# A change to a kernel

A Trainium2 kernel in raw Bass. Each change is traced through the code before it is run; then its result is given, and at the end why.

## The inputs

From the reference program:

~~~python
D_MODEL = 1024
BATCH = 1
SEQ = 256
DEPTH = 1
DEC_BATCH = 8
DEC_SEQ = 4
PAST_LEN = 1024
PAGE_SIZE = 128
SSD_HEADS = 16
SSD_HEAD_DIM = 64
SSD_INNER = SSD_HEADS * SSD_HEAD_DIM
SSD_GROUPS = 2
SSD_STATE = 128
SSD_CONV = 4
SSD_CHUNK = 128
CONV_DIM = SSD_INNER + 2 * SSD_GROUPS * SSD_STATE
ATT_HEADS = 8
ATT_HEAD_DIM = 64
ATT_WIDTH = ATT_HEADS * ATT_HEAD_DIM
DILATED_PATTERNS = ((128, 1), (512, 4), (2048, 16))
MAX_WINDOW = 2048
ATT_BLOCK = 128
MIX_WIDTH = SSD_INNER + ATT_WIDTH
IN_WIDTH = SSD_INNER + CONV_DIM + SSD_HEADS + 3 * ATT_WIDTH
N_EXPERTS = 32
TOP_K = 4
D_EXPERT = D_MODEL
SWIGLU_LIMIT = 7.0
SWIGLU_ALPHA = 1.702
MOE_BLOCK = 128
NORM_EPS = 1e-5
kernel_name = 'hymba_ssd_dilated_swa_moe_step'
_drawn_inputs = setup_inputs
def setup_inputs(seed: int = 0) -> dict:
    key = jax.random.key(seed)
    ks = jax.random.split(key, 24)
    f32 = jnp.float32
    buf = min(MAX_WINDOW, PAST_LEN)
    def nrm(k, shape, scale):
        return scale * jax.random.normal(k, shape, f32)
    dt0 = jnp.exp(jax.random.uniform(ks[7], (DEPTH, SSD_HEADS), f32, math.log(1e-3), math.log(1e-1)))
    return {
        'x_prompt': nrm(ks[0], (BATCH, SEQ, D_MODEL), 1.0),
        'x_sample': nrm(ks[1], (DEC_BATCH, DEC_SEQ, D_MODEL), 1.0),
        'state_conv': nrm(ks[2], (DEPTH, DEC_BATCH, SSD_CONV - 1, CONV_DIM), 1.0),
        'state_ssm': nrm(ks[3], (DEPTH, DEC_BATCH, SSD_HEADS, SSD_HEAD_DIM, SSD_STATE), 0.5),
        'cache_win_k': nrm(ks[4], (DEPTH, DEC_BATCH, buf, ATT_HEADS, ATT_HEAD_DIM), 1.0),
        'cache_win_v': nrm(ks[5], (DEPTH, DEC_BATCH, buf, ATT_HEADS, ATT_HEAD_DIM), 1.0),
        'norm_mix': 1.0 + nrm(ks[6], (DEPTH, D_MODEL), 0.02),
        'w_in': nrm(ks[8], (DEPTH, D_MODEL, IN_WIDTH), D_MODEL ** -0.5),
        'conv_w': nrm(ks[9], (DEPTH, SSD_CONV, CONV_DIM), SSD_CONV ** -0.5),
        'conv_b': nrm(ks[10], (DEPTH, CONV_DIM), 0.02),
        'dt_bias': dt0 + jnp.log(-jnp.expm1(-dt0)),
        'a_log': jnp.log(jax.random.uniform(ks[11], (DEPTH, SSD_HEADS), f32, 1.0, 16.0)),
        'd_skip': 1.0 + nrm(ks[12], (DEPTH, SSD_HEADS), 0.1),
        'ssd_norm': 1.0 + nrm(ks[13], (DEPTH, SSD_INNER), 0.02),
        'att_norm': 1.0 + nrm(ks[14], (DEPTH, ATT_WIDTH), 0.02),
        'w_out': nrm(ks[15], (DEPTH, MIX_WIDTH, D_MODEL), MIX_WIDTH ** -0.5),
        'norm_ffn': 1.0 + nrm(ks[16], (DEPTH, D_MODEL), 0.02),
        'router_w': nrm(ks[17], (DEPTH, D_MODEL, N_EXPERTS), D_MODEL ** -0.5),
        'router_b': nrm(ks[18], (DEPTH, N_EXPERTS), 0.01),
        'w1': nrm(ks[19], (DEPTH, N_EXPERTS, D_MODEL, 2 * D_EXPERT), D_MODEL ** -0.5),
        'b1': nrm(ks[20], (DEPTH, N_EXPERTS, 2 * D_EXPERT), 0.01),
        'w2': nrm(ks[21], (DEPTH, N_EXPERTS, D_EXPERT, D_MODEL), D_EXPERT ** -0.5),
        'b2': nrm(ks[22], (DEPTH, N_EXPERTS, D_MODEL), 0.01),
        'norm_final': 1.0 + nrm(ks[23], (D_MODEL,), 0.02),
    }
def setup_inputs(seed=0):
    import zlib
    import numpy as np
    out = dict(_drawn_inputs(seed))
    spreads = {}
    factors = {'b1': 8.0, 'b2': 8.0, 'norm_final': 2.903}
    for name, (base, spread) in spreads.items():
        noise = np.random.default_rng([zlib.crc32(name.encode()), seed]).standard_normal(out[name].shape)
        drawn = base * np.exp(spread * noise) if base else spread * noise
        out[name] = __import__('jax').numpy.asarray(drawn.astype(out[name].dtype))
    for name, factor in factors.items():
        out[name] = (out[name] * factor).astype(out[name].dtype)
    return out
~~~

## The kernel

This version passes the check below. Parts that the changes do not touch are left out, as marked.

~~~python
from contextlib import ExitStack
import numpy as np
import concourse.bass as bass
from concourse import mybir
F32 = mybir.dt.float32
BF16 = mybir.dt.bfloat16
I32 = mybir.dt.int32
U32 = mybir.dt.uint32
ALU = mybir.AluOpType
ACT = mybir.ActivationFunctionType
AX_X = mybir.AxisListType.X
P = 128
D = 1024
KT = D // P
SEQ = 256
DB, DT = 8, 4
NS = DB * DT
TOK = SEQ + NS
# ... lines 19 to 32 left out
F2 = 2 * D
# ... lines 34 to 100 left out
    own = (row_q[:, None, None] == 0) & ((tok[None, None, :] // DT) == np.arange(DB)[None, :, None])
# ... lines 102 to 205 left out
def hymba_step(nc, a, o):
    ctx = ExitStack()
    with ctx:
        sems = {}
        def sem(name):
            if name not in sems:
                sems[name] = ctx.enter_context(nc.semaphore(name))
            return sems[name]
        ring = ctx.enter_context(nc.sbuf_tensor("ring", [P, RING * SLOT], F32))
        WORDS = 28500
        own = ctx.enter_context(nc.sbuf_tensor("own", [P, WORDS], F32))
# ... lines 217 to 233 left out
        h = d3(take(3 * D), D)
        r_xn = take(3 * D)
        xn = d3(r_xn, D)
        xs = xn
        rstd_rows = [xn[0:ROWS[c], c, 0:P] for c in range(3)]
        rstd_cols = xn[:, 1, 512:512 + TOK]
        r_xnT = take(KT * TOK)
        xnT = d3(r_xnT, TOK)
# ... lines 242 to 263 left out
        stat = take(64)
# ... lines 265 to 299 left out
        Bm = r_xnT[:, 0:G * DB * N].rearrange("p (g b n) -> p g b n", g=G, b=DB)
        St = sub(r_v, 0, SSD)
        GM = sub(r_v, SSD, 2 * P)
        CTm = [sub(r_xnT, G * DB * N, DB * NS), sub(r_v, SSD + 2 * P, DB * NS)]
# ... lines 304 to 310 left out
        neg_max, row_sum, rsum = stat[:, 32:40], stat[:, 40:48], stat[:, 48:50]
        squares = sub(r_qk, 1024 + SSD, 256).bitcast(BF16)
        xT = d3(sub(r_z, F2 // 2, D), 2 * C)
        xg_nat = sub(r_z, F2 // 2 + D, D)
# ... lines 315 to 320 left out
        ysb = sub(r_v, 512, D)
# ... lines 322 to 325 left out
        nfin = sub(r_o, 0, D)
# ... lines 327 to 406 left out
        def _(sp):
# ... lines 408 to 412 left out
            for n, item in enumerate(ITEMS):
# ... lines 414 to 436 left out
                elif item[0] == "w_out":
                    dst, src = d3(slot(s), D), w_out[:, 2 * item[1]:2 * item[1] + 2, :]
# ... lines 439 to 445 left out
            sp.dma_start(d3(slot(w_out_slot(LAST_W_OUT)), D), w_out[:, 2 * LAST_W_OUT:2 * LAST_W_OUT + 2, :]).then_inc(sem(f"slot_full{w_out_slot(LAST_W_OUT)}"), 16)
# ... lines 447 to 471 left out
            sp.wait_ge(sem("y_final"), 1)
# ... lines 473 to 475 left out
        def _(pool):
            nc.gpsimd.memset(xbcP[:, :, 0:3], 0.0).then_inc(zeroed, 1)
            nc.gpsimd.memset(dts, 0.0).then_inc(zeroed, 1)
            nc.gpsimd.memset(stat[:, 60:61], EPS)
            nc.gpsimd.memset(stat[:, 0:24], 1.0).then_inc(zeroed, 1)
# ... lines 481 to 496 left out
                nc.gpsimd.tensor_tensor(d3(y[0:n, c, :], HP), x3, bvec[0:n, 32:48].unsqueeze(2).broadcast_to([n, H, HP]),
                                        ALU.mult).then_inc(sem("X_ready"), 1)
                pool.wait_ge(sem("X_ready"), 2 * c + 1)
                nc.gpsimd.tensor_tensor(x3, x3, dt[0:n, 16 * c:16 * c + 16].unsqueeze(2).broadcast_to([n, H, HP]),
                                        ALU.mult).then_inc(sem("X_ready"), 1)
            pool.wait_ge(sem("att_prompt_out"), 2)
            for i in range(18, len(NAT)):
                wait_nat_out(pool, i)
            nc.gpsimd.memset(r_xnT[:, 0:G * DB * N], 0.0).then_inc(sem("pad_zero"), 1)
            def decays_in(batch):
                c, hb = batch // 4, batch % 4
                n = ROWS[c]
                if batch >= 2:
                    pool.wait_ge(sem("seg_ps"), batch - 1)
                nc.gpsimd.tensor_tensor(
                    dAm[batch % 2].rearrange("p (h s) -> p h s", h=4)[0:n, :, 0:n],
                    gt(c).unsqueeze(1).broadcast_to([n, 4, n]),
                    dA[0:n, 16 * c + 4 * hb:16 * c + 4 * hb + 4].unsqueeze(2).broadcast_to([n, 4, n]),
                    ALU.mult).then_inc(sem("dAm_ready"), 1)
            def gated(c):
                n = ROWS[c]
                pool.wait_ge(sem("z_ready"), c + 1)
                pool.wait_ge(sem("yd_out"), c + 1)
                nc.gpsimd.tensor_tensor(y[0:n, c, :], y[0:n, c, :], z[0:n, c, :], ALU.mult).then_inc(sem("yz_ready"), 1)
            for c in range(3):
                n = ROWS[c]
                for hb in range(4):
                    decays_in(4 * c + hb)
                    if hb == 1 and c:
                        gated(c - 1)
                pool.wait_ge(sem("X_ready"), 2 * c + 2)
                pool.wait_ge(sem("ex_ready"), c + 1)
                if c == 2:
                    pool.wait_ge(sem("st_ps"), 1)
                    nc.gpsimd.memset(Xd[0], 0.0).then_inc(sem("pad_zero"), 1)
                    pool.wait_ge(sem("pad_zero"), 2)
                nc.gpsimd.tensor_tensor(d3(Xd[c % 2][0:n], HP), d3(xs[0:n, c, :], HP), ex[c % 2][0:n, 0:16].unsqueeze(2).broadcast_to([n, H, HP]),
                                        ALU.mult).then_inc(sem("Xd_ready"), 1)
            for g in range(G):
                nc.gpsimd.tensor_tensor(d3(CTm[g], NS), xbcT[:, 10 + g, SEQ:TOK].unsqueeze(1).broadcast_to([P, DB, NS]),
                                        d3(const("seq_cols"), NS), ALU.mult).then_inc(sem("CTm_ready"), 1)
            pool.wait_ge(sem("fin_out"), 16)
            nc.gpsimd.tensor_copy(d3(dAx[0:NS], HP), dA[0:NS, 32:48].unsqueeze(2).broadcast_to([NS, H, HP])).then_inc(sem("dAx_ready"), 1)
            for g in range(G):
                nc.gpsimd.tensor_tensor(Bm[0:NS, g], Bn[0:NS, 2, g * N:(g + 1) * N].unsqueeze(1).broadcast_to([NS, DB, N]),
                                        const("seq_of", NS).unsqueeze(2).broadcast_to([NS, DB, N]), ALU.mult).then_inc(sem("Bm_ready"), 1)
            pool.wait_ge(sem("decayed_act"), 1)
            pool.wait_ge(sem("stT_ps"), DB)
            for j in range(0, 8, 2):
                nc.gpsimd.tensor_tensor(state[:, :, j, :], state[:, :, j, :], edx[:, 8 * j:8 * j + 8].unsqueeze(2).broadcast_to([P, DB, N]),
                                        ALU.mult).then_inc(sem("decayed"), 1)
                if j == 0:
                    gated(2)
            pool.wait_ge(sem("mixT_ps"), len(MIX_TURNS))
            nc.gpsimd.memset(ysb, 0.0).then_inc(sem("ysb_ready"), 1)
            nc.gpsimd.memset(rt[:, 0:820], 0.0).then_inc(zeroed, 1)
            for part in range(3):
                pool.dma_start(b1s[NE * part:NE * part + NE, :], a["b1"][0]).then_inc(sem("b1_in"), 16)
            pool.wait_ge(sem("b1_in"), 48)
            pool.wait_ge(sem("ysb_ready"), 1)
            pool.dma_start(ysb[0:NE, :], a["b2"][0]).then_inc(sem("b1_in"), 16)
            pool.dma_start(nfin, a["norm_final"].partition_broadcast(P)).then_inc(sem("b1_in"), 16)
            b1_parts = sem("b1_parts")
            nc.gpsimd.tensor_copy(b1p[0:96], b1s[0:96]).then_inc(b1_parts, 1)
            pool.wait_ge(b1_parts, 1)
            nc.gpsimd.tensor_tensor(b1_rest[0:96], b1s[0:96], b1p[0:96], ALU.subtract).then_inc(b1_parts, 1)
            pool.wait_ge(b1_parts, 2)
            nc.gpsimd.tensor_copy(b1_mid[0:96], b1_rest[0:96]).then_inc(b1_parts, 1)
            pool.wait_ge(b1_parts, 3)
            nc.gpsimd.tensor_tensor(b1s[64:96], b1_rest[64:96], b1_mid[64:96], ALU.subtract).then_inc(b1_parts, 1)
            nc.gpsimd.tensor_copy(b1p[32:64], b1_mid[32:64]).then_inc(b1_parts, 1)
            pool.wait_ge(b1_parts, 5)
            nc.gpsimd.tensor_copy(b1p[64:96], b1s[64:96]).then_inc(b1_parts, 1)
            pool.wait_ge(b1_parts, 6)
            nc.gpsimd.memset(GT, 0.0).then_inc(sem("moe_free"), 1)
            pool.wait_ge(sem("kv_out"), 64)
            pool.wait_ge(sem("conv_out"), 16 * (DB + 1))
            pool.wait_ge(sem("fin_out"), 16)
            pool.wait_ge(sem("ssm_s_out"), 16 * 8)
            pool.wait_ge(sem("b1_in"), 80)
# ... lines 577 to 584 stand in the diff
                n = ROWS[i]
                nc.scalar.activation(xn[0:n, i, :], h[0:n, i, :], ACT.Square, scale=D ** -0.5, accum_out=stat[0:n, i:i + 1]).then_inc(sem("ss_ready"), 1)
            def norm_rows(call):
                act.wait_ge(sem("ss_ready"), 3 * call + 3)
                nc.scalar.activation(stat[:, 16:19], stat[:, 0:3], ACT.Sqrt, bias=stat[:, 60:61]).then_inc(sem("rt_ready"), 1)
            def norm_tile(c, s):
                n = ROWS[c]
                act.wait_ge(sem("h_mixed"), (2, 5, 3)[c])
                square_sums(c)
                act.wait_ge(sem("ss_ready"), s + 4)
                nc.scalar.activation(stat[0:n, 16 + c:17 + c], stat[0:n, c:c + 1], ACT.Sqrt, bias=stat[0:n, 60:61]).then_inc(sem("rt_ready"), 1)
            def normed_tile(c, s):
                n = ROWS[c]
                act.wait_ge(sem("rstd_ready"), s + 2)
                nc.scalar.activation(xn[0:n, c, :], h[0:n, c, :], ACT.Copy, scale=stat[0:n, 20 + c:21 + c]).then_inc(sem("xn_ready"), 1)
            def gate_exp(c, s):
                n = ROWS[c]
                act.wait_ge(sem("mask_ready"), s + 1)
                nc.scalar.activation(e4[0:n, c], e4[0:n, c], ACT.Exp, accum_out=rs1[0:n, c:c + 1]).then_inc(sem("exp_ready"), 1)
            act.dma_start(consts[:, 0:2 * P], a["consts"][:, 0:2 * P]).then_inc(sem("ident_in"), 16)
            act.dma_start(rows_small[0:8, 0:P], a["norm_mix"][0].rearrange("(k p) -> k p", p=P)).then_inc(sem("vec_in"), 16)
            act.dma_start(rows_small[8:16, 0:P], a["norm_ffn"][0].rearrange("(k p) -> k p", p=P)).then_inc(sem("vec_in"), 16)
            act.dma_start(rows_small[16:24, 0:P], a["ssd_norm"][0].rearrange("(k p) -> k p", p=P)).then_inc(sem("vec_in"), 16)
            act.dma_start(rows_small[24:28, 0:P], a["att_norm"][0].rearrange("(k p) -> k p", p=P)).then_inc(sem("vec_in"), 16)
            for i, name in enumerate(("dt_bias", "a_log", "d_skip")):
                act.dma_start(rows_small[0:1, P + 16 * i:P + 16 * i + 16], a[name]).then_inc(sem("vec_in"), 16)
            act.dma_start(rows_small[0:1, P + 48:P + 80], a["router_b"]).then_inc(sem("vec_in"), 16)
            act.dma_start(rows29[0:24, :], a["state_conv"][0].rearrange("b t c -> (b t) c")).then_inc(sem("rows_in"), 16)
            act.dma_start(rows29[24:28, :], a["conv_w"][0]).then_inc(sem("rows_in"), 16)
            act.dma_start(rows29[28:29, :], a["conv_b"]).then_inc(sem("rows_in"), 16)
            act.wait_ge(zeroed, 3)
            nc.scalar.activation(stat[:, 61:62], stat[:, 60:61], ACT.Sqrt)
            act.wait_ge(sem("x_in"), 32)
            square_sums(0)
            square_sums(2)
            norm_rows(0)
            for k in range(4):
                act.wait_ge(sem("xnT_ps"), k + 1)
                nc.scalar.activation(xnT[:, k, :], ps[:, FIRST_BANK[k], 0:TOK], ACT.Copy).then_inc(sem("xnT_act"), 1)
            act.dma_start(bias_o, a["bias_old"]).then_inc(sem("att_bias_in"), 16)
            act.dma_start(bias_p, a["bias_prompt"].rearrange("p (h k) -> p h k", h=AH)).then_inc(sem("att_bias_in"), 16)
            act.wait_ge(sem("vecs_ready"), 2)
            nc.scalar.activation(bvec[:, 16:32], bvec[:, 16:32], ACT.Exp).then_inc(sem("ea_ready"), 1)
            for kind, i in STEPS:
                if kind == "proj" and i % 2 == 0:
                    what, j, _ = TILES[i]
                    act.wait_ge(sem("proj_ps"), i // 2 + 1)
                    src = ps[:, i % 2, 0:TOK]
                    if what == "q":
                        nc.scalar.activation(qT[:, j, :], src, ACT.Copy, scale=AE ** -0.5).then_inc(sem("proj_out_act"), 1)
                    elif what == "k":
                        nc.scalar.activation(kT[:, j, :], src, ACT.Copy).then_inc(sem("proj_out_act"), 1)
                    elif what == "x":
                        nc.scalar.activation(xbcP[:, j, 3:XS0], src[:, 0:SEQ], ACT.Copy)
                        nc.scalar.activation(d3(xbcP[:, j, XS0:XP], 7)[:, :, 3:7], d3(src[:, SEQ:TOK], DT), ACT.Copy).then_inc(sem("proj_out_act"), 1)
                    else:
                        u = UT.index(i)
                        if u >= 3:
                            act.wait_ge(sem("nat_ps"), NAT.index(UT[u - 3]) + 1)
                        nc.scalar.activation(utmp[:, u % 3, :], src, ACT.Copy).then_inc(sem("proj_out_act"), 1)
                elif kind == "silu":
                    act.wait_ge(sem("conv_ready"), i + 1)
                    src = conv_t[:, i % 2, :]
                    nc.scalar.activation(xbcT[:, i, 0:SEQ], src[:, 0:SEQ], ACT.Silu)
                    nc.scalar.activation(d3(xbcT[:, i, SEQ:TOK], DT), d3(src[:, SEQ:XC], 7)[:, :, 3:7], ACT.Silu).then_inc(sem("silu_ready"), 1)
                elif kind == "nat" and i in NAT_ON_ACT:
                    what, j, _ = TILES[NAT[i]]
                    act.wait_ge(sem("nat_ps"), i + 1)
                    dst, j = {"k": (k_nat, j), "v": (v, j), "z": (z, j), "x": (xs, j)}[what]
                    if what == "x" and j >= 8:
                        dst, j = Bn, j - 8
                    if what == "z" and j == 0:
                        act.wait_ge(sem("score_ps"), DB)
                    nc.scalar.activation(dst[:, 0:2, j * P:(j + 1) * P], d3(ps[:, 2, 0:2 * P], P), ACT.Copy)
                    nc.scalar.activation(dst[0:NS, 2, j * P:(j + 1) * P], ps[0:NS, 2, 2 * P:3 * P], ACT.Copy).then_inc(sem("nat_out_act"), 1)
                elif kind == "exp":
                    act.wait_ge(sem("negmax_ready"), i // 4 + 1)
                    nc.scalar.activation(Pb[:, i, :], Pb[:, i, :], ACT.Exp, bias=neg_max[:, i:i + 1], accum_out=row_sum[:, i:i + 1]).then_inc(sem("score_exp"), 1)
                elif kind == "ptrans":
                    act.wait_ge(sem("ptrans_ps"), i + 1)
                    bank = 6 + i % 2
                    for half in range(2):
                        nc.scalar.activation(Pb[:, i, P * half:P * half + P].rearrange("p (q j c) -> p j q c", q=4, j=4),
                                             ps[:, bank, P * half:P * half + P].rearrange("p (j q c) -> p j q c", j=4, q=4), ACT.Copy)
                    nc.scalar.activation(d3(Pb[0:NS, i, 2 * P:2 * P + 32], 8), d3(ps[0:NS, bank, 2 * P:3 * P], 32)[:, :, 0:8], ACT.Copy).then_inc(sem("PT_ready"), 1)
                elif kind == "dt":
                    act.wait_ge(sem("dt_dve"), 1)
                    nc.scalar.activation(dts[:, 144:192], dts[:, 96:144], ACT.Exp, scale=-1.0).then_inc(sem("dt_act"), 1)
                    act.wait_ge(sem("dt_dve"), 2)
                    nc.scalar.activation(dts[:, 192:240], dts[:, 96:144], ACT.Ln).then_inc(sem("dt_act"), 1)
                elif kind == "conv_out":
# ... lines 676 to 678 left out
                    nc.scalar.activation(conv_o[:, 512 * i:512 * i + 512], ps[0:59, 2, :], ACT.Copy).then_inc(sem("conv_o"), 1)
# ... lines 680 to 683 left out
                elif kind == "p_trans":
                    act.wait_ge(sem("ppT_ps"), i + 1)
                    nc.scalar.activation(PTp[:, i % 2, :], ps[:, 6, 0:3 * P], ACT.Copy).then_inc(sem("ppT_act"), 1)
            def chunk_sums(c):
                n = ROWS[c]
                act.wait_ge(sem("yz_ready"), c + 1)
                for g in range(G):
                    if 2 * c + g:
                        act.wait_ge(sem("y_sums"), 2 * c + g)
                    nc.scalar.activation(squares[0:n], y[0:n, c, 512 * g:512 * g + 512], ACT.Square, scale=512 ** -0.5,
                                         accum_out=stat[0:n, 2 * c + g:2 * c + g + 1]).then_inc(sem("y_sums"), 1)
# ... lines 695 to 698 left out
            for batch in range(12):
# ... lines 700 to 709 left out
                    chunk_sums(0)
                if batch == 10:
                    act.wait_ge(sem("fin_ps"), 1)
                    nc.scalar.activation(fin_nat, ps[:, 6:8, :].rearrange("p a b -> p (a b)"), ACT.Copy).then_inc(sem("fin_ready"), 1)
                    act.wait_ge(sem("fin_ready"), 1)
                    act.dma_start(o["ssm_prompt"].rearrange("(j h) p n -> (h p) j n", j=8), d3(fin_nat, N)).then_inc(sem("fin_out"), 16)
            for b in range(0, DB, 2):
                act.wait_ge(sem("stT_ps"), b + 1)
                if b:
                    act.wait_ge(sem("yo_s_ps"), b - 1)
                nc.scalar.activation(stT[0], ps[:, 0:2, :].rearrange("p a b -> p (a b)"), ACT.Copy).then_inc(sem("stT_act"), 1)
                if b == 2:
                    chunk_sums(1)
                if b == 4:
                    act.wait_ge(sem("decay_ps"), 1)
                    nc.scalar.activation(edx, ps[:, 7, 0:64], ACT.Exp).then_inc(sem("decayed_act"), 1)
            act.wait_ge(sem("stT_ps"), DB)
            act.wait_ge(sem("decayed_act"), 1)
            for j in range(1, 8, 2):
                for b in range(DB):
                    last = nc.scalar.activation(state[:, b, j, :], state[:, b, j, :], ACT.Copy, scale=edx[:, 8 * j + b:8 * j + b + 1])
                last.then_inc(sem("decayed_act"), 1)
                if j == 3:
                    chunk_sums(2)
            act.wait_ge(sem("mix_ss"), 1)
            nc.scalar.activation(dts[:, 0:9], stat[:, 0:9], ACT.Sqrt).then_inc(sem("mix_rt"), 1)
            act.wait_ge(sem("mix_rstd"), 1)
            for g in range(G):
                nc.scalar.activation(y[:, 0, 512 * g:512 * g + 512], y[:, 0, 512 * g:512 * g + 512], ACT.Copy, scale=dts[:, 16 + g:17 + g])
            nc.scalar.activation(att[:, 0, :], att[:, 0, :], ACT.Copy, scale=dts[:, 22:23]).then_inc(sem("mix_ready_act"), 1)
            for c, q, bank in MIX_ON_ACT:
                act.wait_ge(sem("mixT_ps"), MIX_TURNS.index((c, q, bank)) + 1)
                for k in range(4):
                    last = nc.scalar.activation(mixT[:, 4 * q + k, cols(c)], ps[:, bank, P * k:P * k + P], ACT.Copy, scale=vecs[:, 16 + 4 * q + k:17 + 4 * q + k])
                last.then_inc(sem("mixT_act"), 1)
            norm_tile(0, 0)
            norm_tile(2, 1)
            normed_tile(0, 0)
            normed_tile(2, 1)
            act.wait_ge(zeroed, 5)
            gate_exp(0, 0)
            gate_exp(2, 1)
            nc.scalar.activation(stat[:, 61:62], stat[:, 60:61], ACT.Sqrt)
            norm_tile(1, 2)
            normed_tile(1, 2)
            gate_exp(1, 2)
            def evacuate_gather(gathers):
                act.wait_ge(sem("gather_ps"), gathers)
                nc.scalar.activation(xg_nat[:, 0:512].rearrange("t (s o p) -> t s o p", o=W1_ROWS, p=P),
                                     ps[:, 6, :].rearrange("t (s p o) -> t s o p", o=W1_ROWS, p=P), ACT.Copy).then_inc(sem("gather_act"), 1)
            evacuate_gather(1)
            act.wait_ge(sem("moe_free"), 1)
            act.wait_ge(sem("GT_ps"), 1)
            nc.scalar.activation(GT[0:NE], ps[0:NE, 0, 0:TOK], ACT.Copy).then_inc(sem("GT_ready"), 1)
            act.wait_ge(sem("passes_ready"), 1)
            npass = act.value_load(passes_i, min_val=1, max_val=MAX_PASS)
            with act.Fori(0, npass) as p:
                with act.Fori(0, PAIRS) as pair:
                    pt = p * PAIRS + pair
                    for u in range(2):
                        act.wait_ge(sem("glu_ready"), 2 * pt + (u + 1))
                        nc.scalar.activation(sg, xg, ACT.Sigmoid, scale=ALPHA).then_inc(sem("sig_ready"), 1)
                        if u == 1:
                            evacuate_gather(2 * pt + 3)
                        act.wait_ge(sem("gT_ps"), 2 * pt + (u + 1))
                        nc.scalar.activation(gT, ps[:, 0, :], ACT.Copy).then_inc(sem("gT_ready"), 1)
                        if u == 0:
                            act.wait_ge(sem("GT_ps"), pt + 2)
                            nc.scalar.activation(GT, ps[:, 3, 0:TOK], ACT.Copy).then_inc(sem("GT_ready"), 1)
                        act.wait_ge(sem("expert_slot_used"), 2 * RING * pt + (2 + u) * RING)
                        for half in range(2):
                            nc.scalar.activation(ysb[C * u:C * u + C, 512 * half:512 * half + 512],
                                                 ps[C * half:C * half + C, 4, :], ACT.Copy).then_inc(sem("ysb_ready"), 1)
            nc.scalar.activation(stat[:, 61:62], stat[:, 60:61], ACT.Sqrt)
            total = npass * (4 * PAIRS)
            for i in range(3):
                n = ROWS[i]
                act.wait_ge(sem("comb_read"), total + (5, 6, 8)[i])
                square_sums(i)
                act.wait_ge(sem("ss_ready"), 7 + i)
# ... lines 790 to 796 stand in the diff
            def link(ins):
                chain[0] += 1
                ins.then_inc(sem("dve_link"), 1)
                dve.wait_ge(sem("dve_link"), chain[0])
            def both(bank):
                return ps[:, bank:bank + 2, :].rearrange("p a b -> p (a b)")
            def row_scales(call):
                count = 5 if call else 1
                dve.wait_ge(sem("rt_ready"), count)
                nc.vector.reciprocal(stat[:, 20:23], stat[:, 16:19]).then_inc(sem("rstd_ready"), 1)
                dve.wait_ge(sem("rstd_ready"), count)
            dve.wait_ge(zeroed, 3)
            dve.wait_ge(sem("x_in"), 32)
            nc.vector.tensor_tensor_reduce(xn[:, 1, :], h[:, 1, :], h[:, 1, :], 1.0 / D, 0.0, ALU.mult, ALU.add, stat[:, 1:2]).then_inc(sem("ss_ready"), 1)
            row_scales(0)
            for c in range(3):
                ins = nc.vector.tensor_copy(rstd_rows[c], stat[0:ROWS[c], 20 + c:21 + c].broadcast_to([ROWS[c], P]))
            ins.then_inc(sem("rstd_rows_ready"), 1)
            dve.wait_ge(sem("rstd_ps"), 1)
            nc.vector.tensor_copy(rstd_cols, ps[:, 5, 0:TOK])
            dve.wait_ge(sem("vecs_to_lanes"), 1)
            nc.vector.tensor_copy(vecs[:, 0:28], ps[:, 7, 0:28]).then_inc(sem("vecs_ready"), 1)
            nc.vector.tensor_copy(bvec, ps[:, 7, 32:112]).then_inc(sem("vecs_ready"), 1)
            dve.wait_ge(sem("vecs_ready"), 2)
            for k in range(4):
                dve.wait_ge(sem("xnT_act"), k + 1)
                nc.vector.scalar_tensor_tensor(xnT[:, k, :], xnT[:, k, :], vecs[:, k:k + 1], rstd_cols, ALU.mult, ALU.mult).then_inc(sem("xnT_dve"), 1)
            for k in range(4, KT):
                dve.wait_ge(sem("xnT_ps"), k + 1)
                nc.vector.scalar_tensor_tensor(xnT[:, k, :], ps[:, FIRST_BANK[k % 4], 0:TOK], vecs[:, k:k + 1], rstd_cols, ALU.mult, ALU.mult).then_inc(sem("xnT_dve"), 1)
            dve.wait_ge(sem("const_in"), 16)
            def conv_weights():
                dve.wait_ge(sem("vecs_to_lanes"), 2)
                link(nc.vector.tensor_copy(cw, d3(ps[:, 6, 0:CT * 29], 29)))
                dve.wait_ge(zeroed, 1)
                for i in range(CT):
                    ins = nc.vector.tensor_copy(d3(xbcP[:, i, XS0:XP], 7)[:, :, 0:3], d3(cw[:, i, 0:24], 3))
                link(ins)
                dve.wait_ge(sem("ea_ready"), 1)
                link(nc.vector.tensor_scalar(bvec[:, 16:32], bvec[:, 16:32], -1.0, None, ALU.mult))
            for kind, i in STEPS:
                if kind == "proj" and i % 2 == 1:
                    what, j, _ = TILES[i]
                    dve.wait_ge(sem("w_used"), i // 2 + 1)
                    src = ps[:, i % 2, 0:TOK]
                    if what == "q":
                        nc.vector.tensor_scalar(qT[:, j, :], src, AE ** -0.5, None, ALU.mult).then_inc(sem("proj_out_dve"), 1)
                        if i == 1:
                            conv_weights()
                    elif what == "k":
                        nc.vector.tensor_copy(kT[:, j, :], src).then_inc(sem("proj_out_dve"), 1)
                    elif what == "x":
                        nc.vector.tensor_copy(xbcP[:, j, 3:XS0], src[:, 0:SEQ])
                        nc.vector.tensor_copy(d3(xbcP[:, j, XS0:XP], 7)[:, :, 3:7], d3(src[:, SEQ:TOK], DT)).then_inc(sem("proj_out_dve"), 1)
                    else:
                        u = UT.index(i)
                        if u >= 3:
                            dve.wait_ge(sem("nat_ps"), NAT.index(UT[u - 3]) + 1)
                        nc.vector.tensor_copy(utmp[:, u % 3, :], src).then_inc(sem("proj_out_dve"), 1)
                elif kind == "qrep":
                    dve.wait_ge(sem("rep_ps"), 1)
                    for blk in range(4):
                        seen = const("rep_mask")[:, 8 * (blk // 2):8 * (blk // 2) + 8].unsqueeze(1).unsqueeze(3).broadcast_to([P, DB, 8, DT])
                        for j in range(4):
                            last = nc.vector.tensor_tensor(Qz[:, 4 * j + blk].rearrange("p b (m t) -> p b m t", t=DT),
                                                           d3(ps[:, 3, P * blk + NS * j:P * blk + NS * j + NS], DT).unsqueeze(2).broadcast_to([P, DB, 8, DT]), seen, ALU.mult)
                    last.then_inc(sem("Qz_ready"), 1)
                elif kind == "krep":
                    dve.wait_ge(sem("rep_ps"), 2)
                    nc.vector.tensor_copy(kTb[:, :, 2 * P:2 * P + NS].rearrange("p (j m) c -> p m j c", j=4),
                                          ps[:, 4, :].rearrange("p (m j c) -> p m j c", m=4, j=4)).then_inc(sem("krep_ready"), 1)
                elif kind == "ktr":
                    if i:
                        dve.wait_ge(sem("score_ps"), i)
                    for half in range(2):
                        mix_full(dve, ("k", i, half))
                        rows = slot(mix_slot(("k", i, half))).rearrange("p (k m c) -> p k m c", k=4, m=16)
                        to = kTb[:, :, P * half:P * half + P].rearrange("p m (k c) -> p k m c", k=4)
                        for k in range(0, 4, 2):
                            last = nc.vector.transpose(to[:, k:k + 2], rows[:, k:k + 2])
# ... lines 877 to 950 left out
                elif kind == "p_score":
# ... lines 952 to 959 left out
                    nc.vector.tensor_tensor_reduce(Pp[:, i % 2, 0:P], ps[:, bank, 0:P], bias_p[:, i, P:2 * P], 1.0, NEG,
                                                   ALU.add, ALU.max, stat[:, 24:25]).then_inc(sem("pmax"), 1)
                    nc.vector.tensor_tensor_reduce(Pp[:, i % 2, P:3 * P], ps[:, bank, P:3 * P], bias_p[:, i, :], 1.0, NEG,
                                                   ALU.add, ALU.max, stat[:, 25:26]).then_inc(sem("pmax"), 1)
                    dve.wait_ge(sem("pmax"), 2 * i + 2)
                    link(nc.vector.tensor_scalar(stat2(i, 0), stat[:, 24:25], -1.0, None, ALU.mult))
                    nc.vector.tensor_scalar(stat2(i, 1), stat[:, 25:26], -1.0, None, ALU.mult).then_inc(sem("ps_biased"), 1)
# ... lines 967 to 975 left out
            for i in range(3):
                n = ROWS[i]
                link(nc.vector.tensor_tensor_reduce(tmp1[0:n, 0:AW], att[0:n, i, :], att[0:n, i, :], 1.0 / AW, EPS,
                                                    ALU.mult, ALU.add, stat[0:n, 6 + i:7 + i]))
# ... lines 980 to 1052 left out
            nc.vector.tensor_scalar(stat[:, 0:6], stat[:, 0:6], EPS, None, ALU.add).then_inc(sem("mix_ss"), 1)
# ... lines 1054 to 1092 left out
            def row_scale(c, s):
                n = ROWS[c]
                dve.wait_ge(sem("rt_ready"), s + 2)
                nc.vector.reciprocal(stat[0:n, 20 + c:21 + c], stat[0:n, 16 + c:17 + c]).then_inc(sem("rstd_ready"), 1)
            def choose(c, s):
# ... lines 1098 to 1100 left out
                link(nc.vector.scalar_tensor_tensor(logit[0:n, c, :], ps[0:n, LOGIT_BANK[c], 0:NE], stat[0:n, 20 + c:21 + c], bvec[0:n, 48:80], ALU.mult, ALU.add))
# ... lines 1102 to 1161 left out
            nc.vector.tensor_copy(stat[:, 28:29], stat[:, 0:1]).then_inc(sem("hid_read"), 1)
            nc.vector.tensor_copy(stat[:, 29:30], stat[:, 0:1]).then_inc(sem("comb_read"), 4)
            def add_outputs(combines):
                dve.wait_ge(sem("comb_ps"), combines + 1)
                nc.vector.tensor_tensor(h[:, 0, :], h[:, 0, :], both(6), ALU.add).then_inc(sem("comb_read"), 1)
                nc.vector.tensor_tensor(h[0:NS, 2, 0:512], h[0:NS, 2, 0:512], ps[0:NS, 5, :], ALU.add).then_inc(sem("comb_read"), 1)
                nc.vector.tensor_tensor(h[0:NS, 2, 512:D], h[0:NS, 2, 512:D], ps[NS:2 * NS, 5, :], ALU.add).then_inc(sem("comb_read"), 1)
                dve.wait_ge(sem("comb_ps"), combines + 2)
                nc.vector.tensor_tensor(h[:, 1, :], h[:, 1, :], both(1), ALU.add).then_inc(sem("comb_read"), 1)
# ... lines 1171 to 1187 left out
            def expert_inputs(gathers):
                dve.wait_ge(sem("gather_ps"), 2 * gathers)
                nc.vector.tensor_copy(xg_nat[:, 512:D].rearrange("t (s o p) -> t s o p", o=W1_ROWS, p=P),
# ... lines 1191 to 1218 left out
                            dve.wait_ge(sem("comb_read"), 4 * pt + 4)
# ... lines 1220 to 1227 left out
            dve.wait_ge(sem("comb_read"), npass * (4 * PAIRS) + 4)
            dve.wait_ge(sem("comb_ps"), npass * (2 * PAIRS) + 1)
            nc.vector.tensor_tensor(h[:, 0, :], h[:, 0, :], both(6), ALU.add).then_inc(sem("comb_read"), 1)
            dve.wait_ge(sem("comb_ps"), npass * (2 * PAIRS) + 2)
            nc.vector.tensor_tensor(h[:, 1, :], h[:, 1, :], both(1), ALU.add).then_inc(sem("comb_read"), 1)
# ... lines 1233 to 1235 left out
                nc.vector.tensor_tensor(part, part, ps[NS * half:NS * half + NS, 5, :], ALU.add).then_inc(sem("comb_read"), 1)
            dve.wait_ge(sem("b1_in"), 80)
            for i in range(3):
                n = ROWS[i]
                dve.wait_ge(sem("rt_ready"), 5 + i)
                nc.vector.reciprocal(stat[0:n, 20 + i:21 + i], stat[0:n, 16 + i:17 + i]).then_inc(sem("rstd_ready"), 1)
                if i < 2:
                    dve.wait_ge(sem("comb_read"), npass * (4 * PAIRS) + 5 + i)
                    dve.wait_ge(sem("rstd_ready"), 5 + i)
                    nc.vector.scalar_tensor_tensor(h[:, i, :], h[:, i, :], stat[:, 20 + i:21 + i], nfin, ALU.mult, ALU.mult).then_inc(sem("prompt_final"), 1)
        @block.tensor
        def _(pe):
# ... lines 1248 to 1529 left out
            def w_rows(k):
                return d3(slot(w_out_slot(k // 2)), D)[:, k % 2, :]
# ... lines 1532 to 1568 left out
            def gather_tile(c, s):
# ... lines 1570 to 1572 left out
                for half in range(2):
                    last = nc.tensor.matmul(ps[:, 6 + half, :], S1[0:n, c, :], xn[0:n, c, 512 * half:512 * half + 512], start=(s == 0), stop=(s == 2))
# ... lines 1575 to 1647 left out
            def gather():
                for half in range(2):
                    for c in range(3):
                        n = ROWS[c]
                        last = nc.tensor.matmul(ps[:, 6 + half, :], S1[0:n, c, :], xn[0:n, c, 512 * half:512 * half + 512], start=(c == 0), stop=(c == 2))
# ... lines 1653 to 1669 left out
            with pe.Fori(0, npass) as p:
                with pe.Fori(0, PAIRS) as pair:
                    pt = p * PAIRS + pair
                    for u in range(2):
# ... lines 1674 to 1677 left out
                            pe.wait_ge(sem("comb_read"), 4 * pt + 8)
                        pe.wait_ge(sem("hid_read"), et + 1)
                        for m in range(2):
                            for half in range(2):
                                last = nc.tensor.matmul(ps[C * half:C * half + C, 1 + m, :], sel[0:96, u], b1p[0:96, D * half + 512 * m:D * half + 512 * m + 512], start=True, stop=False)
                        if u == 0:
                            pe.wait_ge(sem("xT_ready"), 2 * pt + 2)
                        for k in range(KT):
                            if k % W1_ROWS == 0:
                                pe.wait_ge(sem(f"slot_full{w1_unit(k)}"), 32 * pt + (16 * u + moe_base(w1_unit(k)) + 16))
                            for m in range(2):
                                for half in range(2):
                                    last = nc.tensor.matmul(ps[C * half:C * half + C, 1 + m, :], xT[:, k, C * u:C * u + C],
                                                            slot(k)[:, D * half + 512 * m:D * half + 512 * m + 512], start=False, stop=(k == KT - 1))
# ... lines 1692 to 1695 left out
                            pe.wait_ge(sem("comb_read"), 4 * pt + 4)
# ... lines 1697 to 1717 left out
                        for k in range(KT):
                            if k % W2_ROWS == 0:
                                pe.wait_ge(sem(f"slot_full{w2_unit(k)}"), 32 * pt + (16 * u + moe_base(w2_unit(k)) + 16))
                            for half in range(2):
                                last = nc.tensor.matmul(ps[C * half:C * half + C, 4, :], gT[:, (k % 4) * P + C * (k // 4):(k % 4) * P + C * (k // 4) + C],
                                                        slot(KT + k // 2)[:, D * (k % 2) + 512 * half:D * (k % 2) + 512 * half + 512], start=(k == 0), stop=(k == KT - 1))
# ... lines 1724 to 1726 left out
            pe.wait_ge(sem("comb_read"), npass * (4 * PAIRS) + 4)
# ... lines 1728 to 1740 left out
OUTPUTS = [("y_prompt", (SEQ, D), (1, SEQ, D)), ("y_sample", (NS, D), (DB, DT, D)),
# ... lines 1742 to 1756 left out
~~~

## The check

Each version is built for the chip and then run in the instruction-level simulator with its race detector on. The run must end, and the outputs must be finite and agree with the reference within bounds. A version can fail by a data race, a semaphore race, a deadlock, NaN or inf, wrong values, a read of memory that it has not written, or a refusal by the build. The simulator fills memory that was never written with NaN and refuses most reads of bytes that still belong to an earlier tile.

## Change 1, to the kernel above

~~~diff
--- before.py
+++ after.py
@@ -577,8 +577,7 @@
             pool.wait_ge(sem("passes_ready"), 1)
             npass = pool.value_load(passes_i, min_val=1, max_val=MAX_PASS)
             pool.wait_ge(sem("comb_read"), npass * (4 * PAIRS) + 8)
-            pool.wait_ge(sem("ss_ready"), 9)
-            nc.gpsimd.tensor_tensor(h[0:NS, 2, :], h[0:NS, 2, :], nfin[0:NS], ALU.mult).then_inc(sem("sample_weighted"), 1)
+            nc.gpsimd.tensor_tensor(xn[0:NS, 2, :], h[0:NS, 2, :], nfin[0:NS], ALU.mult).then_inc(sem("sample_weighted"), 1)
         @block.scalar
         def _(act):
             def square_sums(i):
@@ -790,7 +789,7 @@
                 nc.scalar.activation(stat[0:n, 16 + i:17 + i], stat[0:n, i:i + 1], ACT.Sqrt, bias=stat[0:n, 60:61]).then_inc(sem("rt_ready"), 1)
             act.wait_ge(sem("rstd_ready"), 7)
             act.wait_ge(sem("sample_weighted"), 1)
-            nc.scalar.activation(h[0:NS, 2, :], h[0:NS, 2, :], ACT.Copy, scale=stat[0:NS, 22:23]).then_inc(sem("y_final"), 1)
+            nc.scalar.activation(h[0:NS, 2, :], xn[0:NS, 2, :], ACT.Copy, scale=stat[0:NS, 22:23]).then_inc(sem("y_final"), 1)
         @block.vector
         def _(dve):
             chain = [0]
~~~

### Trace

1. The diff, hunk by hunk.
 - Hunk 1 (Pool tail): removes `pool.wait_ge(sem("ss_ready"), 9)`. The destination of the `tensor_tensor` changes from `h[0:NS, 2, :]` to `xn[0:NS, 2, :]`. Inputs `h[0:NS, 2, :]` and `nfin[0:NS]` and the increment of `sample_weighted` stay.
 - Hunk 2 (ScalarE tail): the last Copy reads `xn[0:NS, 2, :]` instead of `h[0:NS, 2, :]`. Its output `h[0:NS, 2, :]`, its scale `stat[0:NS, 22:23]` and its increment of `y_final` stay.

2. Legality and size. `xn = d3(r_xn, D)` comes from `take(3 * D)`, so `xn[0:NS, 2, :]` is 32 partitions by 1024 fp32 words in SBUF, the same shape as `h[0:NS, 2, :]`. Pool touches only SBUF here, which it may. No new space is taken. The operands are legal.

3. Values of `comb_read` at the tail. DVE seeds the semaphore with 4. The loop is counted as `npass * (4 * PAIRS)`, called `total` on ScalarE. After it, DVE waits for total + 4, then adds into `h[:, 0, :]` (total + 5), into `h[:, 1, :]` (total + 6), and into the two halves of the sample rows (total + 7, total + 8). Pool's remaining wait, `npass * (4 * PAIRS) + 8`, is therefore met exactly when `h[0:NS, 2, :]` is complete. Pool's read of `h` is ordered after the last DVE write.

4. Is `nfin` landed for Pool? It is loaded under `b1_in`: 48 for three parts, then `b2` and `nfin` bring it to 80. `pool.wait_ge(sem("b1_in"), 80)` stands before the changed line, which settles that read.

5. Who else uses `xn[0:NS, 2, :]` late? First, TensorE: `gather()` reads `xn[0:n, c, ...]` for c = 2. Its matmuls come in TensorE program order before the final combine that raises `comb_ps` to `npass * (2 * PAIRS) + 2`. The Trainium skill's TensorE page states that matmuls start and complete in program order. DVE waits on that `comb_ps` before the adds that take `comb_read` to total + 8. So Pool's write to `xn` falls after those reads, as far as the printed lines show; the final combine itself is in left-out lines.

6. Second, ScalarE. `square_sums(i)` is `nc.scalar.activation(xn[0:n, i, :], h[0:n, i, :], ACT.Square, ..., accum_out=stat[0:n, i:i + 1])`. Its main output, the squares, goes to `xn[0:n, i, :]`. For i = 2, n = ROWS[2] covers the 32 sample rows, so it writes exactly `xn[0:32, 2, :]`. Does the tail call it? Yes: `for i in range(3): act.wait_ge(sem("comb_read"), total + (5, 6, 8)[i]); square_sums(i)`.
 - i = 0: waits total + 5, writes `xn[:, 0, :]`; then `ss_ready` 7 and a Sqrt.
 - i = 1: waits total + 6, writes `xn[:, 1, :]`; `ss_ready` 8.
 - i = 2: waits total + 8, writes `xn[0:32, 2, :]`; `ss_ready` 9.

7. Is anything left to order Pool's write to `xn[0:32, 2, :]` against the Square of i = 2? Both start from the same condition, `comb_read >= total + 8`. Before the change, `pool.wait_ge(sem("ss_ready"), 9)` made Pool start only after that Square completed. That line is gone. The other Pool waits (`kv_out`, `conv_out`, `fin_out`, `ssm_s_out`, `b1_in`, `passes_ready`) concern far earlier events. In the other direction, ScalarE waits for `sample_weighted` only after its loop, so its Square does not wait on Pool. Two engines write the same 32 x 1024 words with no order: a write-write race on SBUF.

8. Could the later waits cover it? `act.wait_ge(sem("rstd_ready"), 7)` implies the Square and reciprocal are done, and `sample_weighted` implies Pool is done. Both protect the final Copy's read, not the order of the two writes. If the Square lands last, the Copy reads h squared over 1024 in place of h times `nfin`; then `y_sample` would be wrong too.

9. The rest of hunk 2. The Copy writes `h[0:NS, 2, :]`, read earlier by Pool (ordered by `sample_weighted`) and by the Square (ordered through `rstd_ready` 7). The scale `stat[0:NS, 22:23]` comes from the third reciprocal, covered by `rstd_ready` 7. No further hazard and no cycle: Pool now waits for less, so no deadlock arises.

10. Weighing. Dropping the `ss_ready` wait would suit a Pool output nobody else writes, but `xn[0:NS, 2, :]` is the scratch output of `square_sums(2)`. The conflict is unordered on every run, so the race detector should report it whatever the timing; wrong values depend on which write lands last and rank below. The forecast is a data race on `xn[0:32, 2, :]` between Pool's multiply and ScalarE's Square.

Verdict before the run: it fails with a data race (chance of passing: 3 in 100).

### Result

The version failed with a data race.

~~~text
RaceCondition: Single-core race (core 0)
WRITE(own) without proper synchronization with prior op WRITE(own) which is Pool instruction #64, but this WRITE is only synchronized with Pool instructions through #63.
Prior Instruction I-505 :  PL TensorTensor wait:S[comb_read]>=R[Pool_tmp_502] out=[dt.float32@own_set+6694:[[28500, 32], [1, 1024]]] in=[dt.float32@own_set+3622:[[28500, 32], [1, 1024]], dt.float32@own_set+24170:[[28500, 32], [1, 1024]]] op=AluOpType.mult  update:S[sample_weighted]++1
Current Instruction I-1019 : ACT Activation wait:S[comb_read]>=R[Activation_tmp_1016] out=[dt.float32@own_set+6694:[[28500, 32], [1, 1024]], dt.float32@own_set+27324:[[28500, 32], [1, 1]]] in=[dt.float32@own_set+3622:[[28500, 32], [1, 1024]], 0, 0.03125, 0] func=ActivationFunctionType.Square  update:S[ss_ready]++1
~~~

## Trying a fix

Step 7 found this fault: I-505 is Pool's multiply and I-1019 the Square of `square_sums(2)`, both writing at word 6694 over 32 partitions by 1024 words, `xn[0:32, 2, :]`. Pool needs scratch whose last writer precedes it without waiting for that Square.

~~~diff
--- before.py
+++ after.py
@@ -578,5 +578,6 @@
             npass = pool.value_load(passes_i, min_val=1, max_val=MAX_PASS)
             pool.wait_ge(sem("comb_read"), npass * (4 * PAIRS) + 8)
-            nc.gpsimd.tensor_tensor(xn[0:NS, 2, :], h[0:NS, 2, :], nfin[0:NS], ALU.mult).then_inc(sem("sample_weighted"), 1)
+            pool.wait_ge(sem("ss_ready"), 7)
+            nc.gpsimd.tensor_tensor(xn[0:NS, 0, :], h[0:NS, 2, :], nfin[0:NS], ALU.mult).then_inc(sem("sample_weighted"), 1)
         @block.scalar
         def _(act):
@@ -790,5 +791,5 @@
             act.wait_ge(sem("rstd_ready"), 7)
             act.wait_ge(sem("sample_weighted"), 1)
-            nc.scalar.activation(h[0:NS, 2, :], xn[0:NS, 2, :], ACT.Copy, scale=stat[0:NS, 22:23]).then_inc(sem("y_final"), 1)
+            nc.scalar.activation(h[0:NS, 2, :], xn[0:NS, 0, :], ACT.Copy, scale=stat[0:NS, 22:23]).then_inc(sem("y_final"), 1)
         @block.vector
         def _(dve):
~~~

Row block 0 of `xn` is last written by the Square of i = 0, whose increment makes `ss_ready` 7 after three initial and three `norm_tile` increments. Pool waits for it, not for the Square of i = 2, which writes elsewhere. The final Copy reads the new place after `sample_weighted`. Increments 8 and 9 follow the seventh on ScalarE, so the wait is safe, and no cycle arises. A left-out late reader of `xn` is the small remaining risk. Chance of passing: 94 in 100.

The patched version passed the check.

The run confirms that `ss_ready` 7 orders Pool's write behind the Square of i = 0 and that no late user of `xn` row block 0 conflicts; the patched version was not run on a chip. The patch cures the fault. It gives up part of the change: Pool again waits for `ss_ready`, at 7 in place of 9, but keeps its overlap with the Square of i = 2. Redirecting that Square's main output was another place to mend.

## Why change 1 failed

The deciding rule is that two engines' writes to one place need an order between them; the Trainium skill's architecture page calls unsynced concurrent access to the same memory a real hazard.

In the kernel before change 1 Pool wrote `h[0:NS, 2, :]` in place, after `ss_ready` 9, so the Square had read it already.

A chip could be harmed: if Square words land last, the Copy scales squares into `y_sample`. Which lands last is not run.

The trace in hindsight. The forecast was right. Steps 6 and 7 decided it, and they hold: `square_sums(2)` writes `xn[0:32, 2, :]`, and both writers are released at total + 8.

Step 5 rested on left-out lines, the final combine, as it said. The patched version no longer lets Pool write row block 2. The wrong values of step 8 are not run. The pass of the patched version shows no second fault in the lines that the two versions share.

To carry over. When a wait is dropped because an output moves to another buffer, list every late reader and writer of the new buffer, including the unused main output of an instruction kept only for its `accum_out`, and check that each is still ordered against the moved write.
